# A change to a kernel

A Trainium2 kernel in raw Bass. Each change is traced through the code before it is run; then its result is given, and at the end why.

## The inputs

From the reference program:

~~~python
D_MODEL = 1024
BATCH = 1
SEQ = 1024
DEPTH = 2
F32 = jnp.float32
EPS = 1e-6
Q_BLOCK = 128
ROPE_THETA = 500000.0
ROT_FRACTION = 4
SSD_HEADS = 4
SSD_HEAD_DIM = 64
SSD_D_INNER = SSD_HEADS * SSD_HEAD_DIM
SSD_GROUPS = 2
SSD_STATE = 128
SSD_CONV = 4
SSD_CONV_DIM = SSD_D_INNER + 2 * SSD_GROUPS * SSD_STATE
SSD_CHUNK = 128
DSA_HEADS = 4
DSA_HEAD_DIM = 64
IDX_HEADS = 8
IDX_DIM = 64
IDX_TOPK_MAX = 256
MLA_HEADS = 4
MLA_Q_RANK = 256
MLA_KV_RANK = 128
MLA_NOPE = 64
MLA_ROPE = 32
MLA_V = 64
FOX_HEADS = 4
FOX_HEAD_DIM = 64
FOX_FORGET_BIAS_INIT = 2.0
MIX_WIDTH = SSD_D_INNER + DSA_HEADS * DSA_HEAD_DIM + MLA_HEADS * MLA_V + FOX_HEADS * FOX_HEAD_DIM
IN_COLS = sum(IN_SPLITS)
MOE_GROUPS = 4
MOE_EXPERTS_PER_GROUP = 8
MOE_EXPERTS = MOE_GROUPS * MOE_EXPERTS_PER_GROUP
MOE_TOPK = 2
MOE_FF = 256
MOE_BLOCK = 128
kernel_name = 'hybrid_ssd_dsa_mla_fox_hmoe'
~~~

The reference program's inputs, by name, type and shape:

~~~text
x: float32 [1, 1024, 1024]
positions: int32 [1, 1024]
norm_mix: float32 [2, 1024]
w_in: float32 [2, 1024, 3184]
ssd_conv_w: float32 [2, 4, 768]
ssd_conv_b: float32 [2, 768]
ssd_dt_bias: float32 [2, 4]
ssd_a_log: float32 [2, 4]
ssd_d: float32 [2, 4]
ssd_norm: float32 [2, 256]
mla_q_norm: float32 [2, 256]
mla_w_uq: float32 [2, 256, 384]
mla_kv_norm: float32 [2, 128]
mla_w_ukv: float32 [2, 128, 512]
fox_f_bias: float32 [2, 4]
w_out: float32 [2, 1024, 1024]
norm_ffn: float32 [2, 1024]
router_group_w: float32 [2, 1024, 4]
router_group_b: float32 [2, 4]
router_expert_w: float32 [2, 1024, 32]
router_expert_b: float32 [2, 32]
expert_w_gate: float32 [2, 32, 1024, 256]
expert_w_up: float32 [2, 32, 1024, 256]
expert_w_down: float32 [2, 32, 256, 1024]
final_norm: float32 [1024]
~~~

## The kernel

This version passes the check below. Parts that the changes do not touch are left out, as marked.

~~~python
from contextlib import ExitStack
import numpy as np
import concourse.bass as bass
from concourse import mybir
F32 = mybir.dt.float32
I32 = mybir.dt.int32
BF16 = mybir.dt.bfloat16
F16 = mybir.dt.float16
ALU = mybir.AluOpType
ACT = mybir.ActivationFunctionType
AX_X = mybir.AxisListType.X
P = 128
EPS = 1e-6
NEG = -1e30
DEPTH, SEQ, D = 2, 1024, 1024
T = SEQ // P
K = D // P
HALF = 512
NH, HD = 4, 64
# ... lines 20 to 25 left out
GROUPS, PER_GROUP, FF = 4, 8, 256
EXPERTS = GROUPS * PER_GROUP
N_ASSIGN = 2 * SEQ
OVER = N_ASSIGN // P - 1
NW = 4
QUADS = EXPERTS // NW
SINGLES = EXPERTS // 2
HALF_P = P // 2
QUAD_UNITS = 3
QUAD_SINGLES = QUAD_UNITS - 1
UNITS = QUADS * QUAD_UNITS
BLOCKS = UNITS + OVER
SLOT_ROWS = BLOCKS + 1
# ... lines 39 to 41 left out
class Ring:
    def __init__(self):
        self.n = 0
    def next(self):
        self.n += 1
        return self.n - 1
class Chain:
    def __init__(self, eng, sem):
        self.eng, self.sem, self.n = eng, sem, 0
# ... lines 51 to 56 left out
def trunk(nc, x_in, positions, norm_mix, w_in, conv_w, conv_b, dt_bias, a_log, ssd_d, ssd_norm,
# ... lines 58 to 61 left out
    with ctx:
        def sb(name, shape, dt=F32):
            return ctx.enter_context(nc.sbuf_tensor(name, shape, dt))
        X = sb("residual", [P, T, D])
        HT = sb("normed_cols", [P, K, SEQ])
        YT = sb("heads_cols", [P, K, SEQ])
        WR = sb("w_ring", [P, 2, K, HALF])
# ... lines 69 to 72 left out
        before = sb("before", [P, P], BF16)
# ... lines 74 to 99 left out
        def g(off, *shape, dt=F32, parts=P):
            n = int(np.prod(shape))
            v = G[0:parts, off:off + n]
            if dt is not F32:
                v = v.bitcast(dt)
            if len(shape) == 2:
                v = v.rearrange("p (a b) -> p a b", a=shape[0])
            if len(shape) == 3:
                v = v.rearrange("p (a b c) -> p a b c", a=shape[0], b=shape[1])
            return v
        PS = [ctx.enter_context(nc.psum_tensor(f"bank{i}", [P, 2 * HALF], F32)) for i in range(4)]
        def bank(i):
            return PS[i // 2][:, (i % 2) * HALF:(i % 2 + 1) * HALF]
        layer_sems = []
        def sem(name):
            s = ctx.enter_context(nc.semaphore(name))
            layer_sems.append(s)
            return s
# ... lines 118 to 124 left out
        first_w = ctx.enter_context(nc.semaphore("first_w"))
# ... lines 126 to 140 left out
        tr_ready = sem("tr_ready")
        tr_taken = [sem("tr_taken_vec"), sem("tr_taken_act")]
# ... lines 143 to 151 left out
        v2p = sem("vec_to_pe")
        p2v = sem("pe_to_vec")
# ... lines 154 to 196 left out
        over_idx = sem("over_idx")
# ... lines 198 to 200 left out
        xg_in = [sem(f"xg_in{i}") for i in range(QUAD_UNITS)]
# ... lines 202 to 204 left out
        x_turned = sem("x_turned")
        x_lo = sem("x_lo")
        x_hi = sem("x_hi")
        gu_done = sem("gu_done")
        gate_done = sem("gate_done")
        act_done = sem("act_done")
        a_turned = sem("a_turned")
        a_taken = sem("a_taken")
        dn_done = sem("dn_done")
        y_lo = sem("y_lo")
# ... lines 215 to 221 stand in the diff
        def barrier(eng, k):
            eng.drain().then_inc(phase_done, 1)
            reached(eng, k)
        def settled(eng, s, value):
            eng.wait_ge(s, value)
            eng.sem_inc(wait_carrier, 1)
        def wait_later(eng, s, value):
            if not (isinstance(value, int) and value == 0):
                eng.wait_ge(s, value)
        def layer_end(eng, l):
            eng.drain().then_inc(layer_done, 1)
            if eng is nc.sync:
                settled(eng, layer_done, (l + 2) * 5)
# ... lines 235 to 237 left out
            settled(eng, layer_go, l + 2)
        CHUNKS = [
# ... lines 240 to 248 left out
        SSD_CHUNKS, DSA_CHUNKS, LATER_CHUNKS = (0, 1, 2), (3, 4), (5, 6, 7)
# ... lines 250 to 309 left out
        at, junk_at = 8640, 10944
# ... lines 311 to 383 left out
        def stats(tile, h, n, field):
            at = NH * (tile % 2) + h
# ... lines 386 to 399 left out
        wts = g(16600, 2, T)
        dest_i = g(16616, 2, T, dt=I32)
        idx_i = g(16640, SLOT_ROWS, dt=I32)
        normed = g(4096, T, D)
        row_hot = g(12288, T * P, dt=F16).rearrange("p (k n t) -> p k n t", k=2, n=P)
        row_of_slot = g(13312, T * P // 2, dt=F16).rearrange("p (n t) -> p n t", n=P)
        blk_of_slot = g(13824, T * SLOT_ROWS // 2, dt=F16).rearrange("p (n t) -> p n t", n=SLOT_ROWS)
        blk_hot = g(14336, T * SLOT_ROWS, dt=F16).rearrange("p (k n t) -> p k n t", k=2, n=SLOT_ROWS)
        slot_at = g(15104, 2 * T, dt=F16).rearrange("p (a b) -> p a b", a=2)
# ... lines 409 to 415 left out
        key_row = g(15456, EXPERTS, parts=EXPERTS)
        key_junk = g(15488, EXPERTS, parts=EXPERTS)
        key_col, rank_col, base_tmp, base_col, low_col = (g(15520 + i, 1, parts=EXPERTS) for i in range(5))
        base_diag, low_diag, at_rank = (g(15528 + 16 * i, EXPERTS // 2, dt=BF16, parts=EXPERTS) for i in range(3))
        order_i = g(16760, EXPERTS, dt=I32)
        ROUTED = ((0, 4), (4, 6), (6, T))
        WAIT_CHOICE, WAIT_ORDER, WAIT_TABLES, WAIT_ROWS = 14, 9, 24, 28
        Wgu = [buf.rearrange("p a b -> p (a b)").rearrange("p (g k n) -> p g k n", g=2, k=K)
               for buf in (WR[:, 0, :, :], WR[:, 1, :, :], HT[:, 0:4, :], HT[:, 4:8, :])]
        Wd = [YT[:, 2 * i:2 * i + 2, :] for i in range(NW)]
# ... lines 426 to 431 stand in the diff
        sg = g(13312, QUAD_UNITS, FF)
# ... lines 433 to 444 stand in the diff
                sp.dma_start(pos_i, positions.rearrange("b (t p) -> p (b t)", p=P)).then_inc(pos_in, 16)
            sp.dma_start(gain[:, :], norm_mix[0, :].unsqueeze(0).to_broadcast([P, D])).then_inc(gain_in, 16)
# ... lines 447 to 457 stand in the diff
            sp.dma_start(ys_dram[UNITS * P:, :].rearrange("(a p) d -> p a d", p=P),
                         YT[:, 0:1, :].to_broadcast([P, SLOT_ROWS - UNITS, D])).then_inc(setup_dma2, 16)
            layer_end(sp, -1)
            with sp.Fori(0, DEPTH) as l:
                def load_chunk(c):
                    if c >= 2:
                        sp.wait_ge(w_used, c - 1)
                    at = 0
                    spans = CHUNKS[c][0] if c < OUT_CHUNK else [((c - OUT_CHUNK) * HALF, (c - OUT_CHUNK + 1) * HALF)]
                    src = w_in if c < OUT_CHUNK else w_out
                    for a, b in spans:
                        sp.dma_start(WR[:, c % 2, :, at:at + b - a],
                                     src[l, :, a:b].rearrange("(k p) n -> p k n", p=P)).then_inc(w_loaded[c % 2], 16)
                        at += b - a
# ... lines 472 to 476 left out
                for i, v in enumerate((dt_bias, a_log, f_bias)):
                    sp.dma_start(head_par[:, i, :], v[l, :].unsqueeze(0).to_broadcast([P, NH])).then_inc(params_in, 16)
                sp.dma_start(dskip[:, :], ssd_d[l, :].unsqueeze(0).to_broadcast([P, NH])).then_inc(params_in, 16)
                sp.dma_start(rbias[:, 0:GROUPS], rg_b[l, :].unsqueeze(0).to_broadcast([P, GROUPS])).then_inc(params_in, 16)
                sp.dma_start(rbias[:, GROUPS:], re_b[l, :].unsqueeze(0).to_broadcast([P, EXPERTS])).then_inc(params_in, 16)
                for c in range(2, 7):
                    load_chunk(c)
                first = sum(1 for _ in uses(SSD_CHUNKS + DSA_CHUNKS))
                later = list(uses(LATER_CHUNKS))
                for i, (c, use, part, last_use) in enumerate(later):
                    width, name, hs = use[3] if use[0] == "row" else HALF, use[1], slice(part * HALF, (part + 1) * HALF)
                    sp.wait_ge(proj_taken, first + i + 1)
# ... lines 489 to 499 left out
                sp.wait_ge(proj_taken, first + len(later))
                sp.dma_start(HT[64:66, :, :].rearrange("p k (c n) -> p (k c) n", n=P),
                             ones[64:66, :].unsqueeze(1).to_broadcast([2, K * T, P])).then_inc(fox_fixed, 16)
                sp.dma_start(HT[0:HD, :, :], fox_qk_dram.rearrange("(h d) s -> d h s", d=HD)).then_inc(fox_in, 16)
# ... lines 504 to 520 left out
                sp.dma_start(gain[:, :], norm_ffn[l, :].unsqueeze(0).to_broadcast([P, D])).then_inc(gain_in, 16)
# ... lines 522 to 528 left out
                sp.dma_start(gain[:, :], gains_dram[l + 1, :].unsqueeze(0).to_broadcast([P, D])).then_inc(gain_in, 16)
                sp.wait_ge(out_ready, 2 * T)
                def load_gu(e, s):
                    sp.dma_start(Wgu[s][:, 0, :, :], w_gate[l, e].rearrange("(p k) n -> p k n", k=K)).then_inc(gu_in[s], 16)
                    sp.dma_start(Wgu[s][:, 1, :, :], w_up[l, e].rearrange("(p k) n -> p k n", k=K)).then_inc(gu_in[s], 16)
                def load_dn(e, s):
                    sp.dma_start(Wd[s], w_down[l, e].rearrange("(p k) n -> p k n", k=2)).then_inc(dn_in[s], 16)
# ... lines 536 to 543 left out
                load_dn(first_pair[0], 2)
                for s in range(2):
                    sp.wait_ge(xg_in[s], 16)
                load_gu(first_pair[1], 3)
                load_dn(first_pair[1], 3)
                def store_y(u, block, s):
                    sp.wait_ge(y_lo, u + 1)
                    settled(sp, y_hi, u + 1)
                    sp.dma_start(ys_dram[bass.ds(block * P, P), :], yb[:, s, :]).then_inc(y_out[s], 16)
                with sp.Fori(0, QUADS - 1) as quad:
                    for i, ws in enumerate(UNIT_W):
                        u = quad * QUAD_UNITS + i
                        next_ranks = [quad * 2 + (2 + w) if i < QUAD_SINGLES else quad * 2 + (SINGLES + w) for w in ws]
                        which = [chosen_expert(rank) for rank in next_ranks]
                        settled(sp, gu_done, u + 1)
                        for w, e in zip(ws, which):
                            load_gu(e, w)
                        settled(sp, dn_done, u + 1)
# ... lines 562 to 567 stand in the diff
                with sp.Fori(0, OVER) as j:
                    with sp.If(n_over > j):
# ... lines 570 to 585 stand in the diff
                        sp.dma_start(out[0, t * P:(t + 1) * P, :], normed[:, t, :]).then_inc(out_stored, 16)
                layer_end(sp, l)
            sp.wait_ge(out_stored, 16 * T)
        @block.gpsimd
        def _(pool):
            chain = Chain(pool, setup_pool)
# ... lines 592 to 618 left out
            with pool.Fori(0, DEPTH) as l:
# ... lines 620 to 640 left out
                for u in range(UNITS):
                    s = u % QUAD_UNITS
                    at = unit_block(u // QUAD_UNITS, s)
                    if u >= QUAD_UNITS:
                        pool.wait_ge(x_turned, u - QUAD_UNITS + 1)
                    pool.indirect_dma_start(
# ... lines 647 to 671 stand in the diff
                pool.dma_reset(range(nums[0], nums[-1] + 1))
                layer_end(pool, l)
        @block.tensor
        def _(pe):
            tr = Ring()
            def turn(pieces, wait=None):
                r = tr.next()
                if r >= 2:
                    pe.wait_ge(tr_taken[r % 2], r // 2)
                for col, rows, src in pieces:
                    last = pe.transpose(bank(4 + r % 2)[0:rows, col:col + src.shape[0]], src,
                                        ident[0:src.shape[0], 0:src.shape[0]])
                last.then_inc(tr_ready, 1)
                return r
            def use_product(out, c, use, part, steps=range(K)):
                kind, _, at, width = use
                for k in steps:
                    w = WR[:, c % 2, k, at:at + width]
# ... lines 690 to 696 left out
            def turn_normed(first, then=lambda n: None):
                for t in range(T):
                    pe.wait_ge(rows_normed, first + t + 1)
# ... lines 700 to 707 left out
            def setup_use(n):
                if n == 0:
                    pe.wait_ge(first_w, 32)
# ... lines 711 to 713 left out
            with pe.Fori(0, DEPTH) as l:
                tr, proj, lg, och = Ring(), Ring(), Ring(), Ring()
# ... lines 716 to 732 left out
                def attend(*kinds, extra=None):
# ... lines 734 to 770 left out
                    def pair_values(both):
# ... lines 772 to 776 left out
                        for u in sorted({u for u, _, _ in both}):
                            for r in turned[u]:
                                pe.wait_ge(tr_taken[r % 2], r // 2 + 1)
                        for b in range(t + 1):
                            for i, (u, of_unit, h) in enumerate(both):
                                at = (of_unit * (t + 1) + b) * P
# ... lines 783 to 799 left out
                def forget_sums(t, h):
                    if (t, h) == (4, 0):
                        pe.wait_ge(fox_logs, 1)
                        r = tr.next()
                        pe.wait_ge(tr_taken[r % 2], r // 2)
# ... lines 805 to 810 left out
                        m.then_inc(tr_ready, 1)
# ... lines 812 to 837 left out
                pe.wait_ge(v2p, 1)
                dt_a_all = dt_a.rearrange("p c h -> p (c h)")
                pe.matmul(bank(0)[:, 0:T * NH], up_to[:, :], dt_a_all, start=True, stop=True)
                pe.matmul(bank(0)[:, T * NH:2 * T * NH], ones[:, :], dt_a_all, start=True, stop=True).then_inc(p2v, 1)
                pe.wait_ge(silu_done, 1)
                def chunk_rows(c):
# ... lines 844 to 847 left out
                    for h in range(NH):
                        at = ssd_dd[c % 2][:, h * P:(h + 1) * P]
# ... lines 850 to 890 left out
                first = proj.n
                assert first % 4 == 0
                def outputs_read(n):
# ... lines 894 to 900 left out
                    if n == first + 4:
                        pe.wait_ge(setup_dma2, 16)
                        pe.wait_ge(v2p, 2)
# ... lines 904 to 917 left out
                pe.wait_ge(tr_taken[(tr.n - 1) % 2], (tr.n - 1) // 2 + 1)
                pe.wait_ge(tr_taken[tr.n % 2], (tr.n - 2) // 2 + 1)
# ... lines 920 to 956 left out
                pe.wait_ge(v2p, 3)
                turn_rows(lambda t, b: rowE[:, t, b * P:(b + 1) * P], 3)
                pe.wait_ge(tr_taken[(tr.n - 1) % 2], (tr.n - 1) // 2 + 1)
                pe.wait_ge(tr_taken[tr.n % 2], (tr.n - 2) // 2 + 1)
# ... lines 961 to 981 left out
                for c in range(2):
                    slot = (OUT_CHUNK + c) % 2
                    pe.wait_ge(w_loaded[slot], 16 * (sum(len(CHUNKS[x][0]) for x in range(2 + slot, OUT_CHUNK, 2)) + 1))
# ... lines 985 to 996 left out
                def route_tile(t):
                    if t == 0:
                        pe.wait_ge(router_w, 32)
                    for r in (tr.n - 2, tr.n - 1):
                        pe.wait_ge(tr_taken[r % 2], r // 2 + 1)
# ... lines 1002 to 1004 left out
                    if any(t == b - 1 for _, b in ROUTED):
                        m.then_inc(p2v, 1)
# ... lines 1007 to 1043 left out
                pe.wait_ge(v2p, 4)
                ranks(0, ROUTED[-1][0])
                keep_busy(WAIT_CHOICE)
                pe.wait_ge(v2p, 5)
                ranks(ROUTED[-1][0], T).then_inc(p2v, 1)
                keep_busy(WAIT_ORDER)
                pe.wait_ge(v2p, 6)
                places().then_inc(p2v, 1)
                keep_busy(WAIT_TABLES)
                for k in range(2):
                    pe.wait_ge(v2p, 7 + k)
# ... lines 1055 to 1057 left out
                m.then_inc(p2v, 1)
# ... lines 1059 to 1064 left out
                def turn_x_hi(u, s):
                    wait_later(pe, x_hi, u)
                    for k in range(4):
                        m = pe.transpose(bank(1)[:, k * P:(k + 1) * P], xg[:, s, 4 + k:D:K], ident[:, :])
                    m.then_inc(x_turned, 1)
                def rows_of(ws, i):
                    return slice(0, P) if len(ws) == 1 else slice(i * HALF_P, (i + 1) * HALF_P)
                def gate_up(u, ws, s, n):
                    pe.wait_ge(x_lo, u + 1)
                    pe.wait_ge(x_hi, u + 1)
                    for w in ws:
                        pe.wait_ge(gu_in[w], 32 * n)
                    for k in range(K):
                        for i, w in enumerate(ws):
                            rows = rows_of(ws, i)
                            m = pe.matmul(gu_bank(s)[rows, :], xgT[:, s, k, rows], Wgu[w][:, :, k, :],
                                          start=(k == 0), stop=(k == K - 1))
                    m.then_inc(gu_done, 1)
                def turn_a(u, s):
                    pe.wait_ge(act_done, u + 1)
                    wait_later(pe, a_taken, u)
                    for k in range(2):
                        m = pe.transpose(bank(4)[:, k * P:(k + 1) * P], av[:, s, k:FF:2], ident[:, :])
                    m.then_inc(a_turned, 1)
                def down(u, ws, s, n):
                    pe.wait_ge(a_taken, u + 1)
                    for w in ws:
                        pe.wait_ge(dn_in[w], 16 * n)
                    wait_later(pe, y_lo, u)
                    wait_later(pe, y_hi, u)
                    for h in range(2):
                        for k in range(2):
                            for i, w in enumerate(ws):
                                rows = rows_of(ws, i)
# ... lines 1099 to 1104 stand in the diff
                def quad_of(q, first=False, last=False):
                    for i, ws in enumerate(UNIT_W):
                        u, nx, before_ = q * QUAD_UNITS + i, (i + 1) % QUAD_UNITS, (i - 1) % QUAD_UNITS
                        gate_up(u, ws, i, q + 1)
                        finish = not (first and i == 0)
                        if finish:
                            turn_a(u - 1, before_)
# ... lines 1112 to 1117 stand in the diff
                quad_of(1)
                with pe.Fori(2, QUADS - 1) as quad:
                    quad_of(quad)
                quad_of(QUADS - 1, last=True)
                turn_a(UNITS - 1, QUAD_UNITS - 1)
                down(UNITS - 1, UNIT_W[-1], QUAD_UNITS - 1, QUADS)
                n_over = pe.value_load(over_i[0:1, 0:1], min_val=0, max_val=OVER)
                with pe.Fori(0, OVER) as j:
# ... lines 1126 to 1134 stand in the diff
                        if n == 0:
                            settled(pe, first_w, (l + 2) * 32)
                        first_use(n)
                turn_normed(T, next_use)
                layer_end(pe, l)
        @block.scalar
        def _(act):
# ... lines 1142 to 1148 left out
            def take(put):
                r = tr.next()
                if r % 2 == 1:
                    act.wait_ge(tr_ready, r + 1)
                    put(bank(4 + r % 2)).then_inc(tr_taken[1], 1)
            def copy_to(dst, rows=P, width=HALF, scale=None):
                def put(b):
                    src = b[0:rows, 0:width]
                    if len(dst.shape) == 3:
                        src = src.rearrange("p (a b) -> p a b", a=dst.shape[1])
                    if scale is None:
                        return act.activation(dst, src, ACT.Copy)
                    return act.activation(dst, src, ACT.Copy, scale=scale)
                return put
            def norm_tile(t, n):
                act.activation(normed[:, t, :], X[:, t, :], ACT.Square, accum_out=ss[:, t:t + 1]).then_inc(squares, 1)
                act.wait_ge(tile_mean, n)
                act.activation(rstd[:, t:t + 1], ss2[:, t:t + 1], ACT.Sqrt).then_inc(tile_root, 1)
# ... lines 1167 to 1177 stand in the diff
                    act.wait_ge(x_in_sem[t // 2], 16)
                    norm_tile(t, t + 1)
                if t >= 1:
                    take_tile(t - 1)
            layer_end(act, -1)
            with act.Fori(0, DEPTH) as l:
                tr, proj, lg, och = Ring(), Ring(), Ring(), Ring()
                chain = Chain(act, act_chain)
                def evacuate(chunks, put, after=None):
                    for c, use, part, _ in uses(chunks):
                        n = proj.next()
# ... lines 1189 to 1192 left out
                def attend(*kinds, extra=None):
                    p, pT, spread = KINDS[kinds[0]]["at"]
# ... lines 1195 to 1202 left out
                    def spread_sums(tile):
                        act.wait_ge(o_ready, tile + 1)
                        act.activation(spread[:, tile % 2, :], bank(6 + tile % 2)[:, 256:512], ACT.Copy).then_inc(sums_spread, 1)
                    for u in range(len(units) + 3):
# ... lines 1207 to 1210 left out
                        if u < len(units):
# ... lines 1212 to 1216 left out
                            if u >= 2:
                                act.wait_ge(tr_ready, last_turn[u - 2])
# ... lines 1219 to 1261 left out
                def put_filling(i):
                    n = proj.next()
                    act.wait_ge(proj_ready, n + 1)
                    act.activation(rowC[:, i, :], ssd_proj[:, 0:456], ACT.Copy).then_inc(proj_taken, 1)
# ... lines 1266 to 1305 left out
                def relu_unit(u):
                    _, _, c0, c1 = IDX_UNITS[u]
                    n = lg.next()
                    at, w = (n % 2) * HALF, c1 - c0
# ... lines 1310 to 1329 left out
                def put_later(i):
# ... lines 1331 to 1336 left out
                    scale = HD ** -0.5 if name in (("foxqk", 0), ("foxqk", 1)) else 1.0
# ... lines 1338 to 1340 left out
                    act.activation(stage[:, i % 4, 0:width], later_bank(n)[:, 0:width], ACT.Copy,
                                   scale=scale).then_inc(proj_taken, 1)
# ... lines 1343 to 1413 left out
                for t in range(T):
                    n = proj.next()
                    act.wait_ge(proj_ready, n + 1)
                    if t >= 2:
                        act.wait_ge(tr_ready, tr.n)
                    act.activation(q_rows[:, t % 2, :], proj_bank(n)[:, 0:NH * DQ], ACT.Copy).then_inc(proj_taken, 1)
# ... lines 1420 to 1424 left out
                    act.activation(vM[:, t, :, :], kv[:, :, NOPE:], ACT.Copy).then_inc(proj_taken, 1)
# ... lines 1426 to 1431 left out
                for t in range(T + 1):
                    if t >= 1:
                        take_tile(t - 1)
                    if t < T:
                        act.wait_ge(out_taken, 2 * t + 2)
                        norm_tile(t, t + 1)
                act.wait_ge(v2a, 4)
                chain(act.activation(msk[:, :, 0:GROUPS], msk[:, :, 0:GROUPS], ACT.Exp))
                chain(act.activation(sm[:, 5, :], sm[:, 5, :], ACT.Exp))
                act.sem_inc(a2v, 1)
                def take_x(u, s):
                    act.wait_ge(x_turned_lo, u + 1)
                    act.activation(xgT[:, s, 0:4, :], bank(0).rearrange("p (k n) -> p k n", k=4), ACT.Copy).then_inc(x_lo, 1)
# ... lines 1445 to 1454 stand in the diff
                        u, nx, before_ = q * QUAD_UNITS + i, (i + 1) % QUAD_UNITS, (i - 1) % QUAD_UNITS
# ... lines 1456 to 1483 stand in the diff
            chain = Chain(dve, setup_vec)
            dve.wait_ge(pos_in, 16)
            dve.wait_ge(setup_pool, 16)
            chain(dve.memset(one_i, 1))
            chain(dve.memset(YT[:, 0, :], 0.0))
# ... lines 1489 to 1511 left out
            def take(put):
                r = tr.next()
                if r % 2 == 0:
                    dve.wait_ge(tr_ready, r + 1)
                    put(bank(4 + r % 2)).then_inc(tr_taken[0], 1)
            def copy_to(dst, rows=P, width=HALF, scale=None):
                def put(b):
                    src = b[0:rows, 0:width]
                    if len(dst.shape) == 3:
                        src = src.rearrange("p (a b) -> p a b", a=dst.shape[1])
                    if scale is None:
                        return dve.tensor_copy(dst, src)
                    return dve.tensor_scalar(dst, src, scale, None, ALU.mult)
                return put
            def norm_tile(t, square, n):
                dve.wait_ge(squares, square)
                chain(dve.tensor_scalar(ss2[:, t:t + 1], ss[:, t:t + 1], 1.0 / D, EPS, ALU.mult, ALU.add))
                dve.sem_inc(tile_mean, 1)
                dve.wait_ge(tile_root, n)
                chain(dve.reciprocal(rstd[:, t:t + 1], rstd[:, t:t + 1]))
                dve.scalar_tensor_tensor(normed[:, t, :], X[:, t, :], rstd[:, t:t + 1], gain[:, :],
                                         ALU.mult, ALU.mult).then_inc(rows_normed, 1)
            def take_tile(t):
                for b in range(0, K, 4):
                    take(copy_to(HT[:, b:b + 4, t * P:(t + 1) * P]))
            tr = Ring()
# ... lines 1538 to 1545 left out
            with dve.Fori(0, DEPTH) as l:
                tr, lg, och = Ring(), Ring(), Ring()
# ... lines 1548 to 1561 left out
                def attend(*kinds, extra=None):
# ... lines 1563 to 1570 left out
                    def invert_sums(both):
# ... lines 1572 to 1576 left out
                        dve.reciprocal(inverses[:, h // 2, :, :],
                                       stats(tile, h, 2, 2).unsqueeze(2).to_broadcast([P, 2, HD])).then_inc(sums_inverted, 1)
# ... lines 1579 to 1605 left out
                dve.wait_ge(tr_ready, r + 1)
                dve.tensor_copy(par[:, :], bank(4)[:, 0:35]).then_inc(tr_taken[0], 1)
# ... lines 1608 to 1628 left out
                dve.sem_inc(v2p, 1)
                barrier(dve, PHASE["ssd_proj"])
                dve.wait_ge(p2v, 1)
# ... lines 1632 to 1642 left out
                def chunk_in(c):
# ... lines 1644 to 1646 left out
                    dve.wait_ge(tr_taken[r % 2], r // 2 + 1)
# ... lines 1648 to 1693 left out
                dve.sem_inc(v2p, 1)
# ... lines 1695 to 1714 left out
                def score(u):
                    t, pair, c0, c1 = IDX_UNITS[u]
                    n = lg.next()
                    at, w = (n % 2) * HALF, c1 - c0
# ... lines 1719 to 1825 left out
                def pick_and_norm(t, h):
# ... lines 1827 to 1835 left out
                    if (t, h) == (4, 0):
                        sums_turn = tr.n
                        take(put_forget_sums)
                        dve.wait_ge(tr_taken[sums_turn % 2], sums_turn // 2 + 1)
                        dve.sem_inc(f_sums_in, 1)
                    if (t, h) == (4, 2):
                        rows_turn = tr.n
                        take(copy_to(forget_rows[:, 0, :], rows=T * NH, width=P))
                        dve.wait_ge(tr_taken[rows_turn % 2], rows_turn // 2 + 1)
# ... lines 1845 to 1870 left out
                dve.sem_inc(v2p, 1)
# ... lines 1872 to 1903 left out
                def choose(i):
                    a, b = ROUTED[i]
                    n = b - a
                    dve.wait_ge(p2v, 2 + i)
# ... lines 1908 to 1928 left out
                    if i >= 1:
                        dve.sem_inc(v2p, 1)
# ... lines 1931 to 1951 left out
                dve.wait_ge(p2v, 5)
# ... lines 1953 to 1963 left out
                dve.sem_inc(v2p, 1)
                dve.wait_ge(p2v, 6)
# ... lines 1966 to 1982 left out
                chain(dve.tensor_tensor(chosen_at, g(832, 2 * T * EXPERTS).rearrange("p (k t e) -> p k t e", k=2, t=T),
                                        rank[:, :, :].unsqueeze(1).to_broadcast([P, 2, T, EXPERTS]), ALU.mult))
                chain(dve.tensor_reduce(sm[:, 8:10, :], chosen_at, AX_X, ALU.add))
                chain(dve.tensor_copy(dest_i[:, :, :], sm[:, 8:10, :]))
                at_i = dest_i.rearrange("p k t -> p (k t)")
                chain(dve.tensor_scalar(slot_at_i[:, 0, :], at_i, P - 1, None, ALU.bitwise_and))
                chain(dve.tensor_scalar(slot_at_i[:, 1, :], at_i, int(np.log2(P)), None, ALU.logical_shift_right))
                chain(dve.tensor_copy(slot_at, slot_at_i))
                for k in range(2):
                    ks = slice(k * T, (k + 1) * T)
                    chain(dve.tensor_tensor(blk_hot[:, k, :, :], blk_of_slot, slot_at[:, 1:2, ks].to_broadcast([P, SLOT_ROWS, T]),
                                            ALU.is_equal))
                    chain(dve.tensor_tensor(blk_hot[:, k, :, :], blk_hot[:, k, :, :],
                                            tok_h.unsqueeze(1).to_broadcast([P, SLOT_ROWS, T]), ALU.mult))
                    chain(dve.tensor_tensor(row_hot[:, k, :, :], row_of_slot, slot_at[:, 0:1, ks].to_broadcast([P, P, T]),
                                            ALU.is_equal))
                    dve.sem_inc(v2p, 1)
# ... lines 2000 to 2007 stand in the diff
                chain(dve.tensor_scalar(over_f[:, :], over_f[:, :], float(EXPERTS - 1), None, ALU.min))
                chain(dve.tensor_copy(over_i[:, :], over_f[:, :]))
                dve.sem_inc(idx_ready, 1)
                dve.wait_ge(a2v, 5)
                chain(dve.tensor_reduce(gp, msk[:, :, 0:GROUPS], AX_X, ALU.add))
                chain(dve.tensor_scalar(t8, w2, 1.0, None, ALU.add))
# ... lines 2014 to 2033 stand in the diff
                        if not (first and i == 0):
                            take_a(u - 1, before_)
# ... lines 2036 to 2070 stand in the diff
        'router_group_w', 'router_group_b', 'router_expert_w', 'router_expert_b', 'expert_w_gate', 'expert_w_up',
        'expert_w_down', 'final_norm']
def kernel(**inputs):
    import concourse.bacc as bacc
    from concourse.bass_utils import run_bass_kernel_spmd
    nc = bacc.Bacc("TRN2", target_bir_lowering=False, num_devices=1)
# ... lines 2077 to 2081 left out
    out = nc.dram_tensor("out_x", (1, SEQ, D), F32, kind="ExternalOutput").ap()
    h2 = nc.dram_tensor("h2_rows", (SEQ, D), F32, kind="Internal").ap()
    ys = nc.dram_tensor("expert_rows", (SLOT_ROWS * P, D), F32, kind="Internal").ap()
# ... lines 2085 to 2092 left out
~~~

## The check

Each version is built for the chip and then run in the instruction-level simulator with its race detector on. The run must end, and the outputs must be finite and agree with the reference within bounds. A version can fail by a data race, a semaphore race, a deadlock, NaN or inf, wrong values, a read of memory that it has not written, or a refusal by the build. The simulator fills memory that was never written with NaN and refuses most reads of bytes that still belong to an earlier tile.

## Change 1, to the kernel above

~~~diff
--- before.py
+++ after.py
@@ -215,7 +215,7 @@
         y_hi = sem("y_hi")
         y_out = [sem(f"y_out{i}") for i in range(QUAD_UNITS)]
         back_in = [sem(f"back_in{t}") for t in range(T)]
-        back_used = sem("back_used")
+        slot_weights = sem("slot_weights")
         block = ctx.enter_context(nc.Block())
         def reached(eng, k):
             eng.wait_ge(phase_done, 3 * (k + 1))
@@ -426,6 +426,13 @@
         over_f = g(16700, OVER + 1)
         over_i = g(16720, OVER + 1, dt=I32)
         idx_cur = g(16740, 1, dt=I32)
+        w_cur = g(16741, 1)
+        slot_w = g(16928, SLOT_ROWS)
+        row_hot_w = g(12288, T * P, dt=BF16).rearrange("p (k n t) -> p k n t", k=2, n=P)
+        w_hot = g(2592, 3 * T * SLOT_ROWS, dt=BF16).rearrange("p (k i n t) -> p k i n t", k=2, i=3, n=SLOT_ROWS)
+        w_parts = g(3552, 3 * T, dt=BF16).rearrange("p (i k t) -> p i k t", i=3, k=2)
+        w_rest = g(3584, 2, T)
+        blk_one = g(3616, T * SLOT_ROWS // 2, dt=BF16).rearrange("p (n t) -> p n t", n=SLOT_ROWS)
         xg = g(4096, QUAD_UNITS, D)
         xgT = g(7168, QUAD_UNITS * K, P).rearrange("p (s k) n -> p s k n", s=QUAD_UNITS)
         yb = g(10240, QUAD_UNITS, D)
@@ -433,12 +440,14 @@
         av = g(14080, QUAD_UNITS, FF)
         aT = g(14848, QUAD_UNITS * 2, P).rearrange("p (s k) n -> p s k n", s=QUAD_UNITS)
         UNIT_W = ((0,), (1,), (2, 3))
+        OVER_W = 2
         def gu_bank(s):
             return bank((2, 3, 5)[s])
+        def weights_of(block):
+            return slot_w[:, block:block + 1]
         def unit_block(q, i):
             return QUAD_SINGLES * q + i if i < QUAD_SINGLES else SINGLES + q
-        back = [(g(0, T // 2, D)[:, t, :] if t < T // 2 else g(12288, T // 2, D)[:, t - T // 2, :], YT[:, t, :])
-                for t in range(T)]
+        TURN_ORDER = [(0, 0), (1, 0), (2, 0)] + [at for t in range(T) for at in ((t, 1), (t + 3, 0)) if at[0] < T]
         @block.sync
         def _(sp):
             with nc.allow_non_contiguous_dma(reason="1024 positions, once"):
@@ -447,11 +456,11 @@
             for i in range(T // 2):
                 sp.dma_start(X[:, 2 * i:2 * i + 2, :],
                              x_in[0, 2 * i * P:(2 * i + 2) * P, :].rearrange("(t p) d -> p t d", p=P)).then_inc(x_in_sem[i], 16)
-            def load_first(l):
-                for c in range(2):
-                    a, b = CHUNKS[c][0][0]
-                    sp.dma_start(WR[:, c, :, 0:b - a], w_in[l, :, a:b].rearrange("(k p) n -> p k n", p=P)).then_inc(first_w, 16)
-            load_first(0)
+            def load_first(l, c):
+                a, b = CHUNKS[c][0][0]
+                sp.dma_start(WR[:, c, :, 0:b - a], w_in[l, :, a:b].rearrange("(k p) n -> p k n", p=P)).then_inc(first_w, 16)
+            for c in range(2):
+                load_first(0, c)
             sp.dma_start(gains_dram[0:DEPTH, :], norm_mix).then_inc(gains_in, 16)
             sp.dma_start(gains_dram[DEPTH:, :], final_norm.unsqueeze(0)).then_inc(gains_in, 16)
             sp.wait_ge(setup_zero, 1)
@@ -562,6 +571,11 @@
                         for w, e in zip(ws, which):
                             load_dn(e, w)
                         store_y(u, unit_block(quad, i), i)
+                for c in range(2):
+                    sp.wait_ge(gu_done, UNITS - QUAD_UNITS + c + 1)
+                    with sp.If(l < DEPTH - 1):
+                        load_first(nc.s_assert_within(l + 1, 1, DEPTH - 1,
+                                                      skip_runtime_bounds_check_because="the branch has l + 1 < DEPTH"), c)
                 for i in range(QUAD_UNITS):
                     store_y(UNITS - QUAD_UNITS + i, unit_block(QUADS - 1, i), i)
                 n_over = sp.value_load(over_i[0:1, 0:1], min_val=0, max_val=OVER)
@@ -570,16 +584,13 @@
                         u = j + UNITS
                         which = sp.value_load(over_i[0:1, bass.ds(j + 1, 1)], min_val=0, max_val=EXPERTS - 1)
                         settled(sp, gu_done, u)
-                        load_gu(which, 0)
+                        load_gu(which, OVER_W)
                         settled(sp, dn_done, u)
-                        load_dn(which, 0)
+                        load_dn(which, OVER_W)
                         store_y(u, u, 0)
                         settled(sp, y_out[0], (j + (QUADS + 1)) * 16)
                 for s in range(QUAD_UNITS):
                     sp.wait_ge(y_out[s], 16 * QUADS)
-                with sp.If(l < DEPTH - 1):
-                    load_first(nc.s_assert_within(l + 1, 1, DEPTH - 1,
-                                                   skip_runtime_bounds_check_because="the branch has l + 1 < DEPTH"))
                 with sp.If(l > DEPTH - 2):
                     for t in range(T):
                         sp.wait_ge(rows_normed, T + t + 1)
@@ -647,25 +658,28 @@
                         out=xg[:, s, :], out_offset=None, in_=h2_dram,
                         in_offset=bass.IndirectOffsetOnAxis(ap=idx_i[:, at:at + 1], axis=0)).then_inc(xg_in[s], 16)
                 pool.wait_ge(idx_ready, 2)
+                pool.wait_ge(slot_weights, 1)
                 n_over = pool.value_load(over_i[0:1, 0:1], min_val=0, max_val=OVER)
                 with pool.Fori(0, OVER) as j:
                     with pool.If(n_over > j):
                         u = j + UNITS
                         pool.wait_ge(x_turned, u)
                         pool.tensor_copy(idx_cur, idx_i[:, bass.ds(u, 1)]).then_inc(over_idx, 1)
-                        settled(pool, over_idx, j + 1)
+                        pool.tensor_copy(w_cur, slot_w[:, bass.ds(u, 1)]).then_inc(over_idx, 1)
+                        settled(pool, over_idx, j * 2 + 2)
                         pool.indirect_dma_start(
                             out=xg[:, 0, :], out_offset=None, in_=h2_dram,
                             in_offset=bass.IndirectOffsetOnAxis(ap=idx_cur, axis=0)).then_inc(xg_in[0], 16)
                         settled(pool, y_out[0], (j + (QUADS + 1)) * 16)
                 for s in range(QUAD_UNITS):
                     pool.wait_ge(y_out[s], 16 * QUADS)
-                for t in range(T):
-                    for k in range(2):
-                        pool.indirect_dma_start(
-                            out=back[t][k], out_offset=None, in_=ys_dram,
-                            in_offset=bass.IndirectOffsetOnAxis(ap=dest_i[:, k, t:t + 1], axis=0)
-                        ).then_inc(back_in[t], 16)
+                for t, k in TURN_ORDER:
+                    if k == 1:
+                        pool.wait_ge(back_in[t], 16)
+                    pool.indirect_dma_start(
+                        out=X[:, t, :], out_offset=None, in_=ys_dram,
+                        in_offset=bass.IndirectOffsetOnAxis(ap=dest_i[:, k, t:t + 1], axis=0),
+                        compute_op=ALU.add).then_inc(back_in[t], 16)
                 for t in range(T):
                     pool.wait_ge(back_in[t], 32)
                 nums = sorted(s.num for s in layer_sems)
@@ -1099,6 +1113,14 @@
                                 m = pe.matmul(bank(6 + h)[rows, :], aT[:, s, k, rows], Wd[w][:, k, h * HALF:(h + 1) * HALF],
                                               start=(k == 0), stop=(k == 1))
                     m.then_inc(dn_done, 1)
+                def weights_to_slots():
+                    pe.wait_ge(v2p, 9)
+                    for k in range(2):
+                        for t in range(T):
+                            m = pe.matmul(bank(4)[:, HALF // 2:HALF // 2 + 3 * SLOT_ROWS].rearrange("p (i n) -> p i n", i=3),
+                                          row_hot_w[:, k, :, t], w_hot[:, k, :, :, t],
+                                          start=(k == 0 and t == 0), stop=(k == 1 and t == T - 1))
+                    m.then_inc(p2v, 1)
                 keep_busy(WAIT_ROWS)
                 turn_x_lo(0, 0, 1)
                 turn_x_hi(0, 0)
@@ -1112,6 +1134,8 @@
                         if not (last and i == QUAD_UNITS - 1):
                             turn_x_lo(u + 1, nx, q + 1 if nx else q + 2)
                             turn_x_hi(u + 1, nx)
+                        if first and i == 1:
+                            weights_to_slots()
                         if finish:
                             down(u - 1, UNIT_W[before_], before_, q + 1 if i else q)
                 quad_of(0, first=True)
@@ -1126,9 +1150,9 @@
                     with pe.If(n_over > j):
                         turn_x_lo(j + UNITS, 0, j + (QUADS + 1))
                         turn_x_hi(j + UNITS, 0)
-                        gate_up(j + UNITS, UNIT_W[0], 0, j + (QUADS + 1))
+                        gate_up(j + UNITS, (OVER_W,), 0, j + (QUADS + 1))
                         turn_a(j + UNITS, 0)
-                        down(j + UNITS, UNIT_W[0], 0, j + (QUADS + 1))
+                        down(j + UNITS, (OVER_W,), 0, j + (QUADS + 1))
                 barrier(pe, PHASE["experts"])
                 def next_use(n):
                     with pe.If(l < DEPTH - 1):
@@ -1167,11 +1191,6 @@
             def take_tile(t):
                 for b in range(0, K, 4):
                     take(copy_to(HT[:, b:b + 4, t * P:(t + 1) * P]))
-            def take_whole_tile(t):
-                for b in range(0, K, 4):
-                    r = tr.next()
-                    act.wait_ge(tr_ready, r + 1)
-                    copy_to(HT[:, b:b + 4, t * P:(t + 1) * P])(bank(4 + r % 2)).then_inc(tr_taken[r % 2], 1)
             tr = Ring()
             for t in range(T + 1):
                 if t < T:
@@ -1445,10 +1464,10 @@
                 def gate(u, s):
                     act.wait_ge(gu_done, u + 1)
                     act.activation(sg[:, s, :], gu_bank(s)[:, 0:FF], ACT.Silu).then_inc(gate_done, 1)
-                def take_y(u, s, n):
+                def take_y(u, s, n, scale):
                     act.wait_ge(dn_done, u + 1)
                     wait_later(act, y_out[s], n * 16)
-                    act.activation(yb[:, s, 0:HALF], bank(6), ACT.Copy).then_inc(y_lo, 1)
+                    act.activation(yb[:, s, 0:HALF], bank(6), ACT.Copy, scale=scale).then_inc(y_lo, 1)
                 take_x(0, 0)
                 def quad_of(q, first=False, last=False):
                     for i in range(QUAD_UNITS):
@@ -1456,28 +1475,28 @@
                         gate(u, i)
                         if not (last and i == QUAD_UNITS - 1):
                             take_x(u + 1, nx)
+                        if first and i == 1:
+                            act.wait_ge(slot_weights, 1)
                         if not (first and i == 0):
-                            take_y(u - 1, before_, q if i else q - 1)
-                quad_of(0, first=True)
-                quad_of(1)
-                with act.Fori(2, QUADS - 1) as quad:
-                    quad_of(quad)
-                quad_of(QUADS - 1, last=True)
-                take_y(UNITS - 1, QUAD_UNITS - 1, QUADS - 1)
+                            before_q = q if i else q - 1
+                            take_y(u - 1, before_, before_q, weights_of(unit_block(before_q, before_)))
+                for q in range(QUADS):
+                    quad_of(q, first=(q == 0), last=(q == QUADS - 1))
+                take_y(UNITS - 1, QUAD_UNITS - 1, QUADS - 1, weights_of(unit_block(QUADS - 1, QUAD_UNITS - 1)))
                 act.wait_ge(idx_ready, 2)
                 n_over = act.value_load(over_i[0:1, 0:1], min_val=0, max_val=OVER)
                 with act.Fori(0, OVER) as j:
                     with act.If(n_over > j):
                         take_x(j + UNITS, 0)
                         gate(j + UNITS, 0)
-                        take_y(j + UNITS, 0, j + QUADS)
+                        take_y(j + UNITS, 0, j + QUADS, w_cur)
                 barrier(act, PHASE["experts"])
                 for t in range(T + 1):
                     if t < T:
-                        act.wait_ge(back_used, t + 1)
+                        act.wait_ge(back_in[t], 32)
                         norm_tile(t, T + t + 1)
                     if t >= 1:
-                        take_whole_tile(t - 1)
+                        take_tile(t - 1)
                 layer_end(act, l)
         @block.vector
         def _(dve):
@@ -2000,8 +2019,22 @@
                 dve.wait_ge(p2v, 7)
                 chain(dve.tensor_copy(idx_i, bank(2)[:, 0:SLOT_ROWS]))
                 dve.sem_inc(idx_ready, 1)
+                def take_x(u, s):
+                    dve.wait_ge(x_turned, u + 1)
+                    dve.tensor_copy(xgT[:, s, 4:8, :], bank(1).rearrange("p (k n) -> p k n", k=4)).then_inc(x_hi, 1)
+                def gated(u, s):
+                    dve.wait_ge(gate_done, u + 1)
+                    dve.tensor_tensor(av[:, s, :], sg[:, s, :], gu_bank(s)[:, FF:2 * FF], ALU.mult).then_inc(act_done, 1)
+                def take_a(u, s):
+                    dve.wait_ge(a_turned, u + 1)
+                    dve.tensor_copy(aT[:, s, :, :], bank(4)[:, 0:2 * P].rearrange("p (k n) -> p k n", k=2)).then_inc(a_taken, 1)
+                def take_y(u, s, n, scale):
+                    dve.wait_ge(dn_done, u + 1)
+                    wait_later(dve, y_out[s], n * 16)
+                    dve.tensor_scalar(yb[:, s, HALF:], bank(7), scale, None, ALU.mult).then_inc(y_hi, 1)
+                take_x(0, 0)
                 chain(dve.tensor_scalar(over_f[:, 0:1], obase[:, EXPERTS - 1:EXPERTS], float(-FIRST_OVER), None, ALU.add))
-                past = g(12288, OVER, EXPERTS)
+                past = g(2080, OVER, EXPERTS)
                 chain(dve.tensor_tensor(past, obase[:, :].unsqueeze(1).to_broadcast([P, OVER, EXPERTS]),
                                         iota[:, FIRST_OVER:FIRST_OVER + OVER].unsqueeze(2).to_broadcast([P, OVER, EXPERTS]), ALU.is_le))
                 chain(dve.tensor_reduce(over_f[:, 1:OVER + 1], past, AX_X, ALU.add))
@@ -2014,20 +2047,24 @@
                 chain(dve.tensor_tensor(gp, gp, t8, ALU.mult))
                 chain(dve.reciprocal(wts[:, 0, :], gp))
                 chain(dve.tensor_tensor(wts[:, 1, :], wts[:, 0, :], w2, ALU.mult))
-                def take_x(u, s):
-                    dve.wait_ge(x_turned, u + 1)
-                    dve.tensor_copy(xgT[:, s, 4:8, :], bank(1).rearrange("p (k n) -> p k n", k=4)).then_inc(x_hi, 1)
-                def gated(u, s):
-                    dve.wait_ge(gate_done, u + 1)
-                    dve.tensor_tensor(av[:, s, :], sg[:, s, :], gu_bank(s)[:, FF:2 * FF], ALU.mult).then_inc(act_done, 1)
-                def take_a(u, s):
-                    dve.wait_ge(a_turned, u + 1)
-                    dve.tensor_copy(aT[:, s, :, :], bank(4)[:, 0:2 * P].rearrange("p (k n) -> p k n", k=2)).then_inc(a_taken, 1)
-                def take_y(u, s, n):
-                    dve.wait_ge(dn_done, u + 1)
-                    wait_later(dve, y_out[s], n * 16)
-                    dve.tensor_copy(yb[:, s, HALF:], bank(7)).then_inc(y_hi, 1)
-                take_x(0, 0)
+                chain(dve.tensor_copy(w_parts[:, 0, :, :], wts[:, :, :]))
+                chain(dve.tensor_tensor(w_rest, wts[:, :, :], w_parts[:, 0, :, :], ALU.subtract))
+                chain(dve.tensor_copy(w_parts[:, 1, :, :], w_rest))
+                chain(dve.tensor_tensor(w_parts[:, 2, :, :], w_rest, w_parts[:, 1, :, :], ALU.subtract))
+                for k in range(2):
+                    chain(dve.tensor_tensor(blk_one, blk_of_slot, slot_at[:, 1:2, k * T:(k + 1) * T].to_broadcast([P, SLOT_ROWS, T]),
+                                            ALU.is_equal))
+                    chain(dve.tensor_tensor(w_hot[:, k, :, :, :], blk_one.unsqueeze(1).to_broadcast([P, 3, SLOT_ROWS, T]),
+                                            w_parts[:, :, k, :].unsqueeze(2).to_broadcast([P, 3, SLOT_ROWS, T]), ALU.mult))
+                chain(dve.tensor_copy(row_hot_w, row_hot))
+                dve.sem_inc(v2p, 1)
+                def spread_weights():
+                    dve.wait_ge(p2v, 8)
+                    parts = [bank(4)[:, HALF // 2 + i * SLOT_ROWS:HALF // 2 + (i + 1) * SLOT_ROWS] for i in range(3)]
+                    chain(dve.tensor_copy(slot_w, parts[2]))
+                    chain(dve.tensor_tensor(slot_w, slot_w, parts[1], ALU.add))
+                    chain(dve.tensor_tensor(slot_w, slot_w, parts[0], ALU.add))
+                    dve.sem_inc(slot_weights, 1)
                 def quad_of(q, first=False, last=False):
                     for i in range(QUAD_UNITS):
                         u, nx, before_ = q * QUAD_UNITS + i, (i + 1) % QUAD_UNITS, (i - 1) % QUAD_UNITS
@@ -2036,35 +2073,29 @@
                         gated(u, i)
                         if not (last and i == QUAD_UNITS - 1):
                             take_x(u + 1, nx)
+                        if first and i == 1:
+                            spread_weights()
                         if not (first and i == 0):
-                            take_y(u - 1, before_, q if i else q - 1)
-                quad_of(0, first=True)
-                quad_of(1)
-                with dve.Fori(2, QUADS - 1) as quad:
-                    quad_of(quad)
-                quad_of(QUADS - 1, last=True)
+                            before_q = q if i else q - 1
+                            take_y(u - 1, before_, before_q, weights_of(unit_block(before_q, before_)))
+                for q in range(QUADS):
+                    quad_of(q, first=(q == 0), last=(q == QUADS - 1))
                 take_a(UNITS - 1, QUAD_UNITS - 1)
-                take_y(UNITS - 1, QUAD_UNITS - 1, QUADS - 1)
+                take_y(UNITS - 1, QUAD_UNITS - 1, QUADS - 1, weights_of(unit_block(QUADS - 1, QUAD_UNITS - 1)))
                 n_over = dve.value_load(over_i[0:1, 0:1], min_val=0, max_val=OVER)
                 with dve.Fori(0, OVER) as j:
                     with dve.If(n_over > j):
                         take_x(j + UNITS, 0)
                         gated(j + UNITS, 0)
                         take_a(j + UNITS, 0)
-                        take_y(j + UNITS, 0, j + QUADS)
+                        take_y(j + UNITS, 0, j + QUADS, w_cur)
                 barrier(dve, PHASE["experts"])
                 dve.wait_ge(gain_in, 32)
-                def combine(t):
-                    dve.wait_ge(back_in[t], 32)
-                    for k in range(2):
-                        chain(dve.scalar_tensor_tensor(X[:, t, :], back[t][k], wts[:, k, t:t + 1],
-                                                       X[:, t, :], ALU.mult, ALU.add))
-                    dve.sem_inc(back_used, 1)
-                combine(0)
-                for t in range(T):
-                    if t + 1 < T:
-                        combine(t + 1)
-                    norm_tile(t, 4 * T + t + 1, T + t + 1)
+                for t in range(T + 1):
+                    if t < T:
+                        norm_tile(t, 4 * T + t + 1, T + t + 1)
+                    if t >= 1:
+                        take_tile(t - 1)
                 layer_end(dve, l)
 _INS = ['x', 'positions', 'norm_mix', 'w_in', 'ssd_conv_w', 'ssd_conv_b', 'ssd_dt_bias', 'ssd_a_log', 'ssd_d',
         'ssd_norm', 'mla_q_norm', 'mla_w_uq', 'mla_kv_norm', 'mla_w_ukv', 'fox_f_bias', 'w_out', 'norm_ffn',
~~~

### Trace

1. Hunks in order.
 - `back_used` becomes `slot_weights`.
 - New G views: `w_cur`, `slot_w`, `row_hot_w`, `w_hot`, `w_parts`, `w_rest`, `blk_one`. `back` goes, `TURN_ORDER` comes, and `OVER_W = 2`.
 - SP: `load_first(l, c)` moves ahead of the last stores. Overflow experts load into weight slot 2.
 - Pool: waits `slot_weights`, copies `w_cur`, and accumulates rows straight into `X`.
 - PE: `weights_to_slots` into bank 4, columns 256 and up.
 - ACT and DVE: `take_y` scales by a weight, the quad loop is unrolled in Python, and the closing norm shares the transposes.
 - DVE: `take_x(0, 0)` comes earlier, `past` moves to 2080, the weight table is built, and `combine` goes.

2. Sizes. OVER = 15, UNITS = 24, BLOCKS = 39, SLOT_ROWS = 40. `w_hot`: 2592 + 960 = 3552, and its 1920 bf16 elements are 2·3·40·8. `w_parts`: 3552 to 3576. `w_rest`: 3584 to 3600. `blk_one`: 3616 to 3776. `past`: 2080 to 2560. `slot_w`: 16928 to 16968. The new views are disjoint from each other. The homes of `obase`, `rank`, `msk` and `iota`, and the width of G, are in left-out lines, so nothing is claimed about them.

3. Does a unit buffer overwrite a table that is still needed?
 - `row_hot_w` (12288 to 13312) is exactly `yb[:, 2, :]`. That is first written by `take_y(2)` in quad 1, after `dn_done` 3. PE issues `down(2)` after `weights_to_slots`, and DVE has already waited `p2v` 8.
 - `blk_of_slot` (13824 to 13984) lies in `sg[:, 2, :]`. ACT writes that after `gu_done` 3, which needs `x_hi` 3, and DVE issues `take_x(2)` after its chained table code.
 - `slot_at` (15104) lies in `aT` slot 1, which DVE first writes in `take_a(1)`.
 - `past` had to leave 12288 to keep `row_hot`, and it did. These overlaps close.

4. Table arithmetic. The weight is cut into three bf16 parts with the remainder taken in fp32. Each one-hot product is exact. Contraction runs over 128 tokens and over 16 (k, t) pairs, and at most one assignment lands in a slot. The output is [128, 3, 40] against a moving operand of [128, 3, 40], 120 fp32 columns. DVE adds small to large and recovers the weight. `tensor_copy(row_hot_w, row_hot)` is an in-place 2-byte conversion with identical addresses, and PE's earlier fp16 reads ended before `p2v` 7. Empty slots get weight 0.

5. Counts. `v2p` rises at: SSD 1 and 2, 3 after `attend("dsa")`, `choose` 4 and 5, 6, then 7 and 8 in the k loop. The new increment is 9, and PE waits 9. `p2v` reached 7 for the index matmuls, and the new one is 8, which DVE waits. No deadlock: DVE posts 9 before `quad_of`. At i = 1 PE turns x(2) before the weight matmuls, so DVE gets through `take_x(2)` to `spread_weights`. ACT waits `slot_weights` only after `take_x(2)`. The early `take_x(0)` needs x_turned 1, which rests on `idx_ready` 1, already posted.

6. Bank 4. PE at quad 0, i = 1 runs `turn_a(0)` into columns 0 to 256, `turn_x_lo(2)`, `turn_x_hi(2)`, `weights_to_slots` into columns 256 to 376, then `down(0)` with `wait_ge(a_taken, 1)`. Can the weight matmuls meet DVE's `take_a(0)`? `turn_x_hi(2)` waits only `x_hi` 2, posted before `take_a(0)`. No printed wait orders the two. The bytes are disjoint, but the bank is shared, and the Trainium skill (PSUM page) says a TensorE write and a VectorE read of one bank and quadrant at the same time collide even at disjoint columns. What separates them is work: eight fp32 transposes stand between `a_turned` and the first weight matmul, while DVE, already idle, needs one 256-column copy.

7. The reverse side. `spread_weights` reads columns 256 to 376 after `p2v` 8. PE's next bank-4 write is `turn_a(1)`, which waits `act_done` 2 and `a_taken` 1, both posted earlier. Again no semaphore separates them. Between them lie `down(0)` and all of `gate_up(2)`, sixteen 512-column or half-tile matmuls, against three 40-column DVE ops. So no byte race exists, and simultaneous use of the bank is improbable in time. It stays a real exposure. The start flag clearing the bank's bits harms nothing, since the transposes do not accumulate and the 16 matmuls are consecutive.

8. Correction to step 7: unit 2 uses weights 2 and 3 on half rows each, so `gate_up(2)` has 8·2 = 16 matmuls and `gate_up(1)` has 8. The distance stated for unit 2 stands.

9. Early `load_first`. c = 0 waits `gu_done` 22, so unit 21 is done with `WR[:, 0]`. c = 1 waits 23, so unit 22 is done with `WR[:, 1]`. Overflow now uses slot 2 in HT and `Wd[2]`. First trip: `settled(gu_done, 24)` and `dn_done` 24 mean the last users are finished. `gu_in[2]` has eight loads, so the ninth makes 32·9 = 32·(0+9), and `dn_in[2]` 16·9 likewise. PE waits `first_w` at (l+2)·32 before use. Closed.

10. `w_cur`. On trip j Pool writes it after the previous trip's `settled(pool, y_out[0], (j + 8)·16)`. That store followed `y_lo` and `y_hi`, hence both earlier readers. The readers of trip j follow the chain `over_idx` 2j+2, gather, `xg_in`, PE, `dn_done`. `slot_w` is guarded for Pool by `slot_weights`.

11. Accumulating DMAs. The Trainium skill's DMA page says an accumulate is a read and a later write, so each must wait for the earlier one on the same bytes. `TURN_ORDER` gives (0,0),(1,0),(2,0),(0,1),(3,0),(1,1),(4,0)…(7,1), 16 in all, and each k = 1 waits `back_in[t]` ≥ 16. Only the k = 0 copy can have raised that semaphore, so 16 is full landing. They are issued from GpSimd, the queue that page requires for accumulation. ACT reads `X[:, t, :]` after 32, and DVE after `squares`. `ys_dram` rows are complete through `y_out`. The weights are already applied, so the sum equals the old combine.

12. Closing transposes. DVE takes even turns and ACT odd, as in the setup loop, and both `tr` rings advance two per tile. `squares` 4T+t+1, `tile_mean` and `tile_root` T+t+1 are unchanged. Tile t−1 is taken after norm t on both engines, so neither blocks PE. HT is free after the experts barrier.

13. Operands. ACT Copy with a [P, 1] scale fits the ScalarE page's pointer scale. DVE `tensor_scalar` with a [P, 1] operand and one PSUM input is allowed. Pool touches SBUF only. The `w_hot` multiply has three free dims, with broadcasts on its inputs, and no fault shows.

14. Weighing. Data order, counts and values close. The riskiest new access is bank 4 shared by the weight columns and `aT` turns. Its bytes are disjoint and the intervening PE work keeps the accesses apart, though no semaphore does. If anything fails it should be that bank conflict. The forecast is a pass with that reservation.

Verdict before the run: it passes the check (chance of passing: 66 in 100).

### Result

The version failed with a data race.

~~~text
PsumBankConflict: PSUM bank conflict (core 0): DVE READ(bank2) and the earlier PE WRITE(bank2) both use PSUM bank 4, partitions 0-31, and nothing orders them: the earlier instruction is PE instruction #2613 and engine DVE is only synchronized with PE instructions through #2593.
Prior Instruction I-4675 :  PE Matmult out=[dt.float32@bank2_set+256:[[1024, 128], [1, 120]]] in=[dt.bfloat16@group_arena_set+6147:[[34048, 128], [8, 120]], dt.bfloat16@group_arena_set+25603:[[34048, 128], [8, 128]]] start_tensor_calc=False stop_tensor_calc=False tile_size=(128, 128) tile_position=(0, 0) 
Current Instruction I-9740 : DVE TensorCopy wait:S[a_turned]>=1 out=[dt.float32@group_arena_set+14848:[[17024, 128], [1, 256]]] in=[dt.float32@bank2_set:[[1024, 128], [1, 256]]]  update:S[a_taken]++1
~~~

## Trying a fix

Step 6 found it: I-4675 is a `weights_to_slots` matmul into bank 4 (+256, 120 columns), I-9740 is `take_a(0)`. DVE is synchronized only through PE #2593, the matmul is #2613. PE must wait `a_taken` 1. Step 7's reverse gap needs `slot_weights` 1 before `turn_a(1)`.

~~~diff
--- before.py
+++ after.py
@@ -1116,4 +1116,5 @@
                 def weights_to_slots():
                     pe.wait_ge(v2p, 9)
+                    pe.wait_ge(a_taken, 1)
                     for k in range(2):
                         for t in range(T):
@@ -1131,4 +1132,6 @@
                         finish = not (first and i == 0)
                         if finish:
+                            if first and i == 2:
+                                pe.wait_ge(slot_weights, 1)
                             turn_a(u - 1, before_)
                         if not (last and i == QUAD_UNITS - 1):
~~~

Both bank 4 hand-overs gain a semaphore. DVE runs `take_a(0)` before `take_x(2)` and `spread_weights`, and needs only `a_turned` 1, already issued by PE. `spread_weights` needs `p2v` 8, which PE posts before `turn_a(1)`, so neither wait closes a cycle. No count or space changes. The remaining risk is a second fault hidden by this one, in left-out homes of G tables or in the accumulating gathers; a pass is likelier. Chance of passing: 80 in 100.

The patched version passed the check.

The run confirms that with both waits no conflict is reported; the patched version was not run on a chip. The patch cures the fault: each hand-over of `bank(4)` now has a semaphore. It gives up the overlap of the weight matmuls with `take_a(0)` and that of `turn_a(1)` with `spread_weights()`. No run tested either wait alone, so the need for the second rests on the code.

## Why change 1 failed

The rule, from the message and the PSUM skill page, is that two engines need an order per bank and quadrant, not per byte. Before the change the unit loop used `bank(4)` only for the turns of `av`, and `turn_a` waits `a_taken` for the previous read.

By the skill page a chip does not arbitrate: overlapping accesses raise `PSUM_COLLISION` and the read mostly returns wrong data. Whether these two overlap in time there is not run.

The trace in hindsight. Step 6 found the exact pair and even wrote "No printed wait orders the two". It then closed the question with "What separates them is work", assuming that DVE is idle and that eight transposes take long enough. Neither is a semaphore. The check asks for an ordering, so the step should have ended as a fault.

Step 7 did the same for the reverse side. `spread_weights()` comes after `gated(1)` and `take_x(2)` on DVE, so the `act_done` 2 and `a_taken` 1 that `turn_a(1)` waits for say nothing about that read. That is a second unordered pair by the same rule (not run alone). The patched version orders it with `pe.wait_ge(slot_weights, 1)`.

Step 14 carried both over as "a pass with that reservation". The recounts of `v2p`, `p2v`, the 120 columns and the sixteen matmuls of `gate_up(2)` hold.

To carry over. When a new matmul is put into unused columns of a PSUM bank that another engine reads in the same quadrants, find the waits that order the two, in either direction, and those that order the new matmul's own reader against the next write. Disjoint columns and intervening work do not count as order.
